# A change to a kernel

A Trainium2 kernel in raw Bass for eight cores. Each change is traced through the code before it is run; then its result is given, and at the end why.

## The inputs

From the reference program:

~~~python
D_MODEL = 1024
BATCH = 32
SEQ = 2048
DEPTH = 1
DEC_BATCH = 32
DEC_SEQ = 32
PAST_LEN = 4096
CHUNK = 64
D_MIX = D_MODEL
D_LRU = D_MIX // 2
D_CONV = D_MIX - D_LRU
LRU_HEADS = 8
LRU_HEAD_DIM = D_LRU // LRU_HEADS
LRU_CONV_W = 4
LRU_C = 8.0
CM_KERNEL = 31
D_FF = ((8 * D_MODEL // 3 + 127) // 128) * 128
N_MOD = 9
EPS = 1e-6
ADA_SCALE = 0.02
kernel_name = "hybrid_rglru_conformer_stream_step"
def setup_inputs(seed: int = 0) -> dict:
    key = jax.random.key(seed)
    ks = jax.random.split(key, 40)
    def nrm(k, shape, scale):
        return jax.random.normal(k, shape, jnp.float32) * scale
    def gain(k, shape):
        return 1.0 + 0.1 * jax.random.normal(k, shape, jnp.float32)
    u = jax.random.uniform(ks[21], (DEPTH, D_LRU), jnp.float32, minval=0.9, maxval=0.999)
    a_base = u ** (1.0 / LRU_C)
    lru_lambda = jnp.log(a_base) - jnp.log1p(-a_base)
    return {
        "x_prompt": nrm(ks[0], (BATCH, SEQ, D_MODEL), 1.0),
        "x_sample": nrm(ks[1], (DEC_BATCH, DEC_SEQ, D_MODEL), 1.0),
        "state_lru_h": nrm(ks[2], (DEPTH, DEC_BATCH, D_LRU), 0.5),
        "state_lru_conv": nrm(ks[3], (DEPTH, DEC_BATCH, LRU_CONV_W - 1, D_LRU), 1.0),
        "state_cm_conv": nrm(ks[4], (DEPTH, DEC_BATCH, CM_KERNEL - 1, D_CONV), 1.0),
        "c_prompt": nrm(ks[5], (BATCH, D_MODEL), 1.0),
        "c_sample": nrm(ks[6], (DEC_BATCH, D_MODEL), 1.0),
        "w_ada": nrm(ks[7], (DEPTH, D_MODEL, N_MOD * D_MODEL), ADA_SCALE),
        "b_ada": nrm(ks[8], (DEPTH, N_MOD * D_MODEL), 0.01),
        "ffn1_g": gain(ks[9], (DEPTH, D_MODEL)),
        "ffn1_wg": nrm(ks[10], (DEPTH, D_MODEL, D_FF), D_MODEL ** -0.5),
        "ffn1_wu": nrm(ks[11], (DEPTH, D_MODEL, D_FF), D_MODEL ** -0.5),
        "ffn1_wd": nrm(ks[12], (DEPTH, D_FF, D_MODEL), D_FF ** -0.5),
        "mix_g": gain(ks[13], (DEPTH, D_MODEL)),
        "w_in": nrm(ks[14], (DEPTH, D_MODEL, 2 * D_LRU + 2 * D_CONV), D_MODEL ** -0.5),
        "lru_conv_w": nrm(ks[15], (DEPTH, LRU_CONV_W, D_LRU), LRU_CONV_W ** -0.5),
        "lru_conv_b": nrm(ks[16], (DEPTH, D_LRU), 0.01),
        "lru_wa": nrm(ks[17], (DEPTH, LRU_HEADS, LRU_HEAD_DIM, LRU_HEAD_DIM), LRU_HEAD_DIM ** -0.5),
        "lru_ba": nrm(ks[18], (DEPTH, D_LRU), 0.01),
        "lru_wx": nrm(ks[19], (DEPTH, LRU_HEADS, LRU_HEAD_DIM, LRU_HEAD_DIM), LRU_HEAD_DIM ** -0.5),
        "lru_bx": nrm(ks[20], (DEPTH, D_LRU), 0.01),
        "lru_lambda": lru_lambda,
        "cm_dw_w": nrm(ks[22], (DEPTH, CM_KERNEL, D_CONV), CM_KERNEL ** -0.5),
        "cm_dw_b": nrm(ks[23], (DEPTH, D_CONV), 0.01),
        "cm_ln_g": gain(ks[24], (DEPTH, D_CONV)),
        "cm_ln_b": nrm(ks[25], (DEPTH, D_CONV), 0.01),
        "out_g_lru": gain(ks[26], (DEPTH, D_LRU)),
        "out_g_conv": gain(ks[27], (DEPTH, D_CONV)),
        "w_out": nrm(ks[28], (DEPTH, D_MIX, D_MODEL), D_MIX ** -0.5),
        "ffn2_g": gain(ks[29], (DEPTH, D_MODEL)),
        "ffn2_wg": nrm(ks[30], (DEPTH, D_MODEL, D_FF), D_MODEL ** -0.5),
        "ffn2_wu": nrm(ks[31], (DEPTH, D_MODEL, D_FF), D_MODEL ** -0.5),
        "ffn2_wd": nrm(ks[32], (DEPTH, D_FF, D_MODEL), D_FF ** -0.5),
        "final_g": gain(ks[33], (D_MODEL,)),
    }
~~~

## The kernel

This version passes the check below. Parts that the changes do not touch are left out, as marked.

~~~python
import contextlib
import numpy as np
import concourse.bass as bass
import concourse.mybir as mybir
from concourse.bass_utils import run_bass_kernel_spmd
F32 = mybir.dt.float32
BF16 = mybir.dt.bfloat16
AF = mybir.ActivationFunctionType
ALU = mybir.AluOpType
NCORES = 8
D = 1024
DFF = 2816
NJ = DFF // 128
DL = 512
SEQ = 2048
DSEQ = 32
NPT = 4 * SEQ
NST = 4 * DSEQ
NTOK = NPT + NST
# ... lines 20 to 26 stand in the diff
        h.append(x)
        i = len(h) - 1
        while i and h[i] < h[(i - 1) >> 1]:
# ... lines 30 to 58 left out
        def f(*a, **kw):
            self.rec.append((name, a, kw))
            return _FakeIns()
        return f
def _esz(ap):
    return 2 if ap.dtype == BF16 else 4
def _free(ap):
    n = 1
    for d in ap.shape[1:]:
        n *= int(d)
    return n
class Bank:
    probe = None
# ... lines 72 to 81 left out
class Prog:
    ENGS = ('pe', 'act', 'dve', 'pool', 'sp')
    TBL = {AF.Sqrt: ('sqrt_and_others',), AF.Silu: ('silu_and_others',),
# ... lines 85 to 91 left out
        self.ops = []
# ... lines 93 to 96 left out
        self.coll = None
        self.free = {'m': [3, 4, 5], 's': [6]}
    def sb(self, name, shape, dt, off):
        return self.nc.alloc_sbuf_tensor_at(name, list(shape), dt, offset=self.base + off)
    def bytes_of(self, ap):
# ... lines 102 to 112 left out
        if rng is None:
            lo = ap.offset * es
            hi = lo + sum(abs(s) * (c - 1) for s, c in dims) * es + es
# ... lines 116 to 130 left out
        for x in starts:
            lo = rng[0] + (e0 + x) * es
            hi = lo + span * es
            toks.update(range(lo // gr, (hi - 1) // gr + 1))
        return [('s' if small else 'S', g) for g in toks], self.quad(p0, dims[0][1])
    def tokens(self, aps):
        d = {}
        for ap in aps:
            if ap.tensor.name not in self.untracked:
                toks, m = self.bytes_of(ap)
                for t in toks:
                    d[t] = d.get(t, 0) | m
        return d.items()
    @staticmethod
    def quad(p0, n):
        m = 0
# ... lines 147 to 159 stand in the diff
        fn(fk)
        idx = len(self.ops)
        outs, ins = [], []
        c = l = 0.0
        tbl = None
        dma = False
        for name, a, kw in fk.rec:
            o1, i1 = [], []
            for i, v in enumerate(a):
                if isinstance(v, bass.AP):
                    (o1 if i == 0 else i1).append(v)
            for k, v in kw.items():
                if isinstance(v, bass.AP):
                    (o1 if k in ('out', 'accum_out') else i1).append(v)
            if kw.get('accum_op') is not None:
                i1.extend(o1)
            dma = name.startswith('dma_start')
# ... lines 177 to 180 left out
            if name == 'activation':
                tbl = self.TBL.get(kw.get('func'), tbl)
        deps = set()
        ops = self.ops
# ... lines 185 to 191 left out
        for t, m in self.tokens(outs):
            e = self.track.setdefault(t, ([], []))
            for w, wm in e[0]:
                if wm & m:
                    deps.add(w)
            for r, rm in e[1]:
                if rm & m:
                    deps.add(r)
            outtok.append((e, m))
        for e, m in outtok:
            kr = [(r, rm & ~m) for r, rm in e[1] if rm & ~m]
            kw_ = [(w, wm & ~m) for w, wm in e[0] if wm & ~m]
            if grp is not None:
                kw_ += [(w, wm & m) for w, wm in e[0] if wm & m and ops[w]['grp'] == grp]
            e[0][:] = kw_ + [(idx, m)]
            e[1][:] = kr
# ... lines 208 to 214 stand in the diff
        return all(need.count(x) <= len(self.free[x]) for x in need)
    def put(self, entry):
        eng, fn, kw, bs = entry
        for b in bs:
            if b.b is None:
                b.b = self.free[b.pool].pop(0)
        self.add(eng, fn, **kw)
        for b in bs:
            b.uses -= 1
            if not b.uses:
                self.free[b.pool].append(b.b)
    def cost(self, eng, name, a, kw, outs, ins):
        out = outs[0] if outs else None
# ... lines 228 to 265 stand in the diff
        n = len(ops)
        bats = {}
        for i, o in enumerate(ops):
            if o['bat'] is not None:
                bats.setdefault(o['bat'], []).append(i)
        for b in bats.values():
            for i in b[1:]:
                ops[b[0]]['deps'] |= {d for d in ops[i]['deps'] if d not in b}
        users = [[] for _ in range(n)]
        ndep = [0] * n
        for i, o in enumerate(ops):
            ndep[i] = len(o['deps'])
            for d in o['deps']:
                users[d].append(i)
# ... lines 280 to 287 left out
        dmafree = 0.0
# ... lines 289 to 296 left out
        while left:
# ... lines 298 to 322 left out
            if e == 'act' and lasttbl is not None:
                i = min(av)
                if not self.fits(ops[i], lasttbl) and st - rt[i] < 3000.0:
# ... lines 326 to 329 left out
                    elif soon:
# ... lines 331 to 334 left out
                        av.append(i)
# ... lines 336 to 339 left out
            o = ops[i]
            c = o['cost']
            if e == 'act' and not self.fits(o, lasttbl):
                c += 1300.0
                lasttbl = o['tbl'][0]
                o['load'] = lasttbl
            tfree[e] = st + c
# ... lines 347 to 353 stand in the diff
            self.order[e].append(i)
            self.gorder.append(i)
            done[i] = 1
            left -= 1
            for u in users[i]:
                if fin > rt[u]:
                    rt[u] = fin
# ... lines 361 to 368 left out
    def fits(o, tbl):
        return o['tbl'] is None or tbl in o['tbl']
    def emit(self, stack):
        nc = self.nc
        ops = self.ops
# ... lines 374 to 396 left out
        for i in self.gorder:
            o = ops[i]
            e = o['eng']
            kn = known[e]
            need = {}
            dneed = {}
            for d in o['deps']:
                p = ops[d]
                if p['dma']:
                    if dknown[e].get(p['sem'], 0) < p['val']:
                        if dneed.get(p['sem'], (0, 0))[0] < p['val']:
# ... lines 408 to 415 left out
            for s, (v, d) in dneed.items():
                dknown[e][s] = v
                o['waits'].append(d)
# ... lines 419 to 421 left out
            for f, d in sorted(need.items(), key=lambda x: -ops[x[1]]['st']):
# ... lines 423 to 426 left out
                o['waits'].append(d)
# ... lines 428 to 445 left out
        def run(en, eng):
            for i in self.order[en]:
                o = ops[i]
                for d in o['waits']:
                    p = ops[d]
                    if p['dma']:
                        eng.wait_ge(dsem[p['sem']], p['val'])
                    else:
                        eng.wait_ge(esem[p['eng']], p['val'])
                if o.get('load'):
                    eng.preload_act_table_set(o['load'])
                ins = o['fn'](eng)
                if o['dma']:
                    ins.then_inc(dsem[o['sem']], 16)
                elif o.get('used'):
                    ins.then_inc(esem[en], 1)
            if en == 'sp':
                for s, v in sorted(dcnt.items()):
                    eng.wait_ge(dsem[s], v)
# ... lines 465 to 477 left out
        def _(e):
            run('sp', e)
def build_program():
    nc = bass.Bass("TRN2", target_bir_lowering=False)
    S = Prog(nc)
    es = contextlib.ExitStack()
    def din(name, shape):
        a = nc.dram_tensor(name, list(shape), F32, kind="ExternalInput").ap()
        S.untracked.add(a.tensor.name)
        return a
    def dout(name, shape):
        a = nc.dram_tensor(name, list(shape), F32, kind="ExternalOutput").ap()
        S.untracked.add(a.tensor.name)
        return a
    def dint(name, shape, dt=F32):
# ... lines 493 to 504 stand in the diff
    wabd = din("wabd", [128, 2 * 4 * 128])
    dstkd = din("dstkd", [128, 16 * 8 * 32])
    cmhd = din("cmhd", [128, 4 * 120])
    lchd = din("lchd", [128, 4 * 16])
    yd = dout("yd", [128, 8 * NTOK])
    o_h = dout("o_h", [128, 4 * NSEQ])
    o_lc = dout("o_lc", [128, 4 * NSEQ * 3])
    o_cm = dout("o_cm", [128, 4 * NSEQ * 30])
    def segs_of(c0, n):
# ... lines 514 to 531 stand in the diff
        home.append((t, c0 - FT[t][0]))
    x1d = [dint("x1_%d" % t, [128, 8 * n]) for t, (c0, n) in enumerate(FT)]
    hmd = [dint("hm_%d" % t, [128, 8 * n], BF16) for t, (c0, n) in enumerate(FT)]
    wguB = dint("wguB", [NJ, 128, 2 * 8 * 128], BF16)
    wddB = dint("wddB", [8, 128, NJ * 128], BF16)
    winB = dint("winB", [16, 128, 8 * 128], BF16)
    woutB = dint("woutB", [128, 8 * D], BF16)
    cud = [dint("cu_%d" % s, [128, 4, 31 + (SEQ if s < 4 else DSEQ)], BF16) for s in range(NSEQ)]
    PS = [es.enter_context(nc.psum_tensor("ps%d" % i, [128, 512], F32)) for i in range(8)]
    for i in range(8):
        S.banks[PS[i].name] = i
    so = [0]
    def small(name, shape, dt):
        n = int(np.prod(shape[1:])) * (2 if dt == BF16 else 4)
# ... lines 546 to 554 left out
    cT = small("cT", [128, 8, NSEQ], BF16)
# ... lines 556 to 563 left out
    S.add('sp', lambda e: e.dma_start(out=cTf[:], in_=cTd.rearrange("p (k s) -> p k s", k=8)))
    S.add('sp', lambda e: e.dma_start(out=badT[:], in_=badd))
    S.add('sp', lambda e: e.dma_start(out=g3T[:], in_=g3d.rearrange("p (k s) -> p k s", k=3)))
    S.add('sp', lambda e: e.dma_start(out=fgT[:], in_=fgd))
    S.add('dve', lambda e: e.memset(ones[:], 1.0))
    for i, v in enumerate((EPS, 1.0, -0.6931471805599453)):
        S.add('dve', lambda e, i=i, v=v: e.memset(epsc[:, i:i + 1], v))
    S.add('act', lambda e: e.activation(out=cT[:], in_=cTf[:], func=AF.Silu))
    W0 = SMALL
    class Lay:
        def __init__(self, off):
            self.off = off
        def __call__(self, name, shape, dt):
            n = int(np.prod(shape[1:])) * (2 if dt == BF16 else 4)
            o = self.off
            self.off += (n + 63) & ~63
            assert S.base + W0 + self.off <= nc.sbuf_usable_end, (name, self.off)
# ... lines 581 to 594 stand in the diff
        bias = badT[:, kk * 8:kk * 8 + 8].unsqueeze(2).to_broadcast([128, 8, 8])
        dst = (AB_B, AB_A, AB_G)[role][:, k3]
        S.add('dve', lambda e: e.tensor_tensor(out=dst, in0=src, in1=bias, op=ALU.add))
        if role == 1:
            S.add('dve', lambda e: e.scalar_tensor_tensor(
                out=dst, in0=dst, scalar=1.0, in1=g3T[:, k3, :].unsqueeze(2).to_broadcast([128, 8, 8]), op0=ALU.add, op1=ALU.mult))
        elif role == 2 and k3 != 1:
            S.add('dve', lambda e: e.tensor_scalar(out=dst, in0=dst, scalar1=0.5, scalar2=None, op0=ALU.mult))
    bid = [0]
    def rstd(out, ps, n):
        bid[0] += 1
        b = bid[0]
        S.add('act', lambda e: e.activation(out=out, in_=ps() if callable(ps) else ps, func=AF.Ln, scale=1.0 / n, bias=epsc[:, 0:1]), bat=b)
        S.add('act', lambda e: e.activation(out=out, in_=out, func=AF.Exp, scale=-0.5), bat=b)
    def hprime(out, x, rs, k3, k, segs):
        for (s, o, n, _) in segs:
# ... lines 611 to 616 left out
    def resid(x, ps, k3, k, segs):
        for (s, o, n, _) in segs:
            S.add('dve', lambda e, s=s, o=o, n=n: e.scalar_tensor_tensor(
                out=x[:, o:o + n], in0=(ps() if callable(ps) else ps)[:, o:o + n], scalar=AB_G[:, k3, k, s:s + 1], in1=x[:, o:o + n],
                op0=ALU.mult, op1=ALU.add))
    def mmg(out, pairs, start=True, stop=True):
        def f(e):
            o = out() if callable(out) else out
            for i, (l, r) in enumerate(pairs):
                x = e.matmul(o, lhsT=l, rhs=r, start=start and i == 0, stop=stop and i == len(pairs) - 1)
            return x
        S.add('pe', f)
    LA = Lay(0)
    Wgu = LA("Wgu", [128, NJ, 2, 8, 128], BF16)
    Wd = LA("Wd", [128, 8, NJ, 128], BF16)
    ACT0 = LA.off
    hT1 = LA("hT1", [128, 8, NT], BF16)
    aT1 = LA("aT1", [128, NJ, NT], BF16)
    XA = [LA("XA%d" % i, [128, 8, NT], F32) for i in range(2)]
    sg1 = [LA("sgA%d" % i, [128, NT], BF16) for i in range(2)]
# ... lines 637 to 644 stand in the diff
    CMZ = S.sb("CMZ", [128, 4, 31], BF16, stg + 1920 + 1024)
    def loadx(t):
        c0, n = FT[t]
        S.add('sp', lambda e: e.dma_start(out=XA[t % 2][:, :, 0:n], in_=kn(xd[:, 8 * c0:8 * (c0 + n)], n)))
    def sumsq(x, k, n, bank, sq):
        q = sq[k % len(sq)]
        S.add('act', lambda e: e.activation(out=q[:, 0:n], in_=x, func=AF.Square))
        mmg(PS[bank][:, 0:n], [(ones[:], q[:, 0:n])], k == 0, k == 7)
    def stats1(t):
        n = FT[t][1]
        for k in range(8):
            sumsq(XA[t % 2][:, k, 0:n], k, n, 6, sq1)
        rstd(rs1[:, 0:n], PS[6][:, 0:n], D)
    def hp1(t):
        for k in range(8):
            hprime(hT1[:, k], XA[t % 2][:, k], rs1, 0, k, segs_of(*FT[t]))
    def hm1(t):
        n = FT[t][1]
        rstd(rs1[:, 0:n], PS[7][:, 0:n], D)
        for k in range(8):
# ... lines 665 to 673 stand in the diff
    S.add('pool', lambda e: e.memset(CMZ[:], 0.0))
    S.add('pool', lambda e: e.memset(CMB[:], 0.0))
# ... lines 676 to 678 left out
    for s in range(4):
        S.add('sp', lambda e, s=s: e.dma_start(out=cud[s][:, :, 0:31], in_=CMZ[:]))
        S.add('sp', lambda e, s=s: e.dma_start(out=cud[4 + s][:, :, 0:31], in_=CMB[:, :, s, :]))
    for a in range(2):
        S.add('dve', lambda e, a=a: e.tensor_scalar(out=der[:, :, a], in0=V5T[:, :, 5 + a], scalar1=0.5, scalar2=None, op0=ALU.mult))
    S.add('act', lambda e: e.activation(out=der[:, :, 2], in_=V5T[:, :, 7], func=AF.Exp, scale=-1.0), bat='d')
    S.add('act', lambda e: e.activation(out=der[:, :, 2], in_=der[:, :, 2], func=AF.Ln, bias=epsc[:, 1:2]), bat='d')
    S.add('dve', lambda e: e.tensor_scalar(out=der[:, :, 3], in0=der[:, :, 2], scalar1=-4.0, scalar2=None, op0=ALU.mult))
# ... lines 687 to 706 stand in the diff
    ps1 = [0, 1, 2, 3, 4]
    def bank1():
        nb[0] += 1
        return PS[ps1[nb[0] % 5]]
    for t in range(NF):
        c0, nt = FT[t]
        X = XA[t % 2]
        for kk in kinds.get(t, ()):
            mod_kind(kk, slab1, 5)
        for j in range(NJ):
            if j == 2 and t > 0:
                hm1(t - 1)
            if j == 3 and t + 1 < NF:
                loadx(t + 1)
            if j == 12 and t + 1 < NF:
                stats1(t + 1)
            if t >= 2 and j % 6 == 5 and casts:
                o, i = casts.pop()
                S.add('pool', lambda e, o=o, i=i: e.dma_start(out=o, in_=i))
            pg, pu = bank1(), bank1()
            mmg(pg[:, 0:nt], [(Wgu[:, j, 0, k, :], hT1[:, k, 0:nt]) for k in range(8)])
            mmg(pu[:, 0:nt], [(Wgu[:, j, 1, k, :], hT1[:, k, 0:nt]) for k in range(8)])
            sj = sg1[j % 2]
            S.add('act', lambda e, pg=pg, sj=sj, nt=nt: e.activation(out=sj[:, 0:nt], in_=pg[:, 0:nt], func=AF.Silu))
            S.add('dve', lambda e, j=j, pu=pu, sj=sj, nt=nt: e.tensor_tensor(
# ... lines 732 to 739 stand in the diff
            sumsq(X[:, m, 0:nt], m, nt, 7, sq1)
            if m % 4 == 3:
# ... lines 742 to 747 stand in the diff
    Wab = LB("Wab", [128, 2, 4, 128], BF16)
    Dst = LB("Dst", [128, 16, 8, 32], BF16)
# ... lines 750 to 755 left out
    TI = LB("TI", [128, 4, MN], F32)
    GL = LB("GL", [128, 4, MN], F32)
# ... lines 758 to 764 stand in the diff
    vq = LB("vq", [128, 4, MN], BF16)
    RS = [LB("RS%d" % i, [128, MN], F32) for i in range(3)]
# ... lines 767 to 769 left out
    Wout = LB("Wout", [128, 8, D], BF16)
# ... lines 771 to 774 left out
    aT2 = LB("aT2", [128, NJ, NT], BF16)
    X2 = [LB("X2_%d" % i, [128, 8, NT], F32) for i in range(2)]
# ... lines 777 to 780 left out
    for m in (0, 2, 12 // 2 * 2, 8, 4, 6, 14, 10):
        S.add('sp', lambda e, m=m: e.dma_start(out=Win[:, m:m + 2], in_=winB[m:m + 2].rearrange("m p (k n) -> p m k n", k=8)))
# ... lines 783 to 793 stand in the diff
    def bankf():
        nf[0] += 1
        return PS[nf[0] % 3]
    def pair(p, nt):
        return p[:].rearrange("p (c n) -> p c n", c=2)[:, :, 0:nt]
    def mixer(i):
        c0, nt = MIX[i]
        t, off = home[i]
        fn = FT[t][1]
        segs = segs_of(c0, nt)
        lx = LX[i % 2]
        lxp = LX[(i - 1) % 2]
        lo = []
        w = 0
        for (s, o, n, b) in segs:
            lo.append(w)
            w += 3 + n
# ... lines 811 to 817 stand in the diff
            elif b == 0:
                S.add('pool', lambda e, w=w: e.memset(lx[:, :, w:w + 3], 0.0))
            else:
                S.add('pool', lambda e, w=w: e.tensor_copy(out=lx[:, :, w:w + 3], in_=lxp[:, :, pl:pl + 3]))
        def ends(s, o, n, b):
            return s >= 4 or b + n == SEQ
        def zmm(p, m, col):
            mmg(lambda: p[:, col:col + nt], [(Win[:, m, k, :], hTm[:, k, 0:nt]) for k in range(8)])
        L = S.coll = []
        for h in range(2):
# ... lines 828 to 830 left out
            for (s, o, n, b), w in zip(segs, lo):
# ... lines 832 to 857 left out
        for c in range(4):
            S.add('act', lambda e, c=c: e.activation(out=TI[:, c, 0:nt], in_=TR[:, c, 0:nt], func=AF.Exp,
                                                     scale=der[:, c, 2:3], bias=der[:, c, 2:3]), bat=bt)
        for c in range(4):
            S.add('act', lambda e, c=c: e.activation(out=TR[:, c, 0:nt], in_=TR[:, c, 0:nt], func=AF.Exp,
                                                     scale=der[:, c, 3:4], bias=der[:, c, 3:4]), bat=bt)
        S.add('act', lambda e: e.activation(out=TI[:, :, 0:nt], in_=TI[:, :, 0:nt], func=AF.Ln, scale=-0.99999988,
                                            bias=epsc[:, 1:2]), bat=bt)
        S.add('act', lambda e: e.activation(out=TI[:, :, 0:nt], in_=TI[:, :, 0:nt], func=AF.Exp, scale=0.5,
                                            bias=epsc[:, 2:3]), bat=bt)
# ... lines 868 to 896 left out
        for h in range(2):
# ... lines 898 to 902 left out
            S.add('act', lambda e, pa=pa: e.activation(out=tC[:, :, 0:nt], in_=pair(pa, nt), func=AF.Tanh, scale=0.5))
            S.add('dve', lambda e, h=h, pv=pv: e.scalar_tensor_tensor(
                out=U[:, 2 * h:2 * h + 2, 0:nt], in0=tC[:, :, 0:nt], scalar=1.0, in1=pair(pv, nt), op0=ALU.add, op1=ALU.mult))
            for (s, o, n, b) in segs:
                S.add('sp', lambda e, h=h, s=s, o=o, n=n, b=b: e.dma_start(
                    out=cud[s][:, 2 * h:2 * h + 2, 31 + b:31 + b + n], in_=U[:, 2 * h:2 * h + 2, o:o + n]))
                if ends(s, o, n, b):
# ... lines 910 to 912 left out
                    S.add('dve', lambda e, h=h, s=s: e.tensor_scalar(
                        out=CMO[s % 2][:, 2 * h:2 * h + 2, :], in0=CMO[s % 2][:, 2 * h:2 * h + 2, :], scalar1=0.5, scalar2=None, op0=ALU.mult))
# ... lines 915 to 942 stand in the diff
        mmg(lambda: z2[:, 0:nt], [(ones[:], vb[:, c, 0:nt]) for c in range(4)])
        mmg(lambda: z2[:, 256:256 + nt], [(ones[:], vq[:, c, 0:nt]) for c in range(4)])
        S.add('act', lambda e: e.activation(out=RS[1][:, 0:nt], in_=z2[:, 0:nt], func=AF.Copy, scale=1.0 / DL))
# ... lines 946 to 951 left out
        S.add('pool', lambda e: e.tensor_tensor(out=V[:, :, 0:nt], in0=V[:, :, 0:nt], in1=bc(RS[1]), op=ALU.subtract))
        S.add('dve', lambda e: e.tensor_tensor(out=V[:, :, 0:nt], in0=V[:, :, 0:nt], in1=bc(RS[2]), op=ALU.mult))
        for c in range(4):
            S.add('act', lambda e, c=c: e.activation(out=V[:, c, 0:nt], in_=V[:, c, 0:nt], func=AF.Silu, scale=vs(c, 40), bias=vs(c, 41)))
        S.add('act', lambda e: e.activation(out=vq[:, :, 0:nt], in_=V[:, :, 0:nt], func=AF.Square))
        z3 = Bank('s')
        mmg(lambda: z3[:, 0:nt], [(ones[:], vq[:, c, 0:nt]) for c in range(4)])
        rstd(RS[1][:, 0:nt], lambda: z3[:, 0:nt], DL)
        for c in range(4):
# ... lines 961 to 966 stand in the diff
            p = bankm()
            for m in (2 * h, 2 * h + 1):
                mmg(lambda p=p, m=m: p[:, 256 * (m % 2):256 * (m % 2) + nt],
                    [(Wout[:, k, m * 128:(m + 1) * 128], MT[:, k, 0:nt]) for k in range(8)])
            for m in (2 * h, 2 * h + 1):
                resid(X[:, m, off:off + nt], lambda p=p, m=m: p[:, 256 * (m % 2):256 * (m % 2) + nt], 1, m, segs)
            q = sq2[h % 2]
            q2 = q[:].rearrange("p (c n) -> p c n", c=2)[:, :, 0:nt]
            S.add('act', lambda e, h=h, q2=q2: e.activation(out=q2, in_=X[:, 2 * h:2 * h + 2, off:off + nt], func=AF.Square))
            mmg(lambda: z4[:, 0:nt], [(ones[:], q2[:, 0, :]), (ones[:], q2[:, 1, :])], h == 0, h == 3)
        rstd(rsX[:, off:off + nt], lambda: z4[:, 0:nt], D)
        S.coll = None
        return P, L, C, E
    def merge(F, ms, fm):
        tot = sum(len(x) for m in ms for x in m)
        iF = iM = 0
        for P, L, C, E in ms:
            for x in P:
                S.put(x)
                iM += 1
            il = ic = ie = 0
            while il < len(L) or ic < len(C) or ie < len(E):
                while iF < len(F) and iF * tot < iM * len(F) * fm:
                    S.put(F[iF])
                    iF += 1
                if il == len(L) and ic == len(C):
                    x = E[ie]
                    ie += 1
                else:
                    l = ic == len(C) or (il < len(L) and il * len(C) <= ic * len(L))
                    if not S.fits_banks(L[il] if l else C[ic]):
                        l = not l
                    if l:
                        x = L[il]
                        il += 1
                    else:
                        x = C[ic]
                        ic += 1
                S.put(x)
                iM += 1
        for x in F[iF:]:
            S.put(x)
    def hp2(t):
        S.coll = r = []
        for k in range(8):
            hprime(hT2[:, k], X2[t % 2][:, k], rsX, 2, k, segs_of(*FT[t]))
        S.coll = None
# ... lines 1014 to 1016 left out
    def ffn2(t):
        c0, nt = FT[t]
        segs = segs_of(c0, nt)
        X = X2[t % 2]
        S.coll = r = []
# ... lines 1022 to 1034 left out
        for m in range(8):
            p = bankf()
            for h in range(2):
                w = rdn[nd[0] % NDN]
                nd[0] += 1
                S.add('sp', lambda e, m=m, h=h, w=w: e.dma_start(out=w[:], in_=kn(wddB[m][:, h * 1408:(h + 1) * 1408], 128)))
                mmg(p[:, 0:nt], [(w[:, j, :], aT2[:, 11 * h + j, 0:nt]) for j in range(11)], h == 0, h == 1)
            resid(X[:, m], p, 2, m, segs)
            sumsq(X[:, m, 0:nt], m, nt, 7, sq2)
        rstd(rsY[:, 0:nt], PS[7][:, 0:nt], D)
        for m in range(8):
            S.add('dve', lambda e, m=m: e.scalar_tensor_tensor(
                out=X[:, m, 0:nt], in0=X[:, m, 0:nt], scalar=fgT[:, m:m + 1], in1=rsY[:, 0:nt], op0=ALU.mult, op1=ALU.mult))
            if m % 4 == 3:
                S.add('sp', lambda e, m=m: e.dma_start(out=kn(yd[:, 8 * c0:8 * (c0 + nt)], nt)[:, m - 3:m + 1, :],
                                                       in_=X[:, m - 3:m + 1, 0:nt]))
# ... lines 1051 to 1057 stand in the diff
        if t + 1 < NF:
            merge(hp2(t + 1), [], 1.0)
    S.add('sp', lambda e: e.dma_start(out=o_h, in_=LHO[:].rearrange("p c v -> p (c v)")))
# ... lines 1061 to 1075 stand in the diff
    v5 = np.concatenate([
        f(inp['lru_conv_w'])[0], f(inp['lru_conv_b']), f(inp['lru_ba']), f(inp['lru_bx']), f(inp['lru_lambda']),
        f(inp['cm_dw_w'])[0], f(inp['cm_dw_b']), f(inp['cm_ln_g']), f(inp['cm_ln_b']),
        f(inp['out_g_lru']), f(inp['out_g_conv'])], axis=0)
    assert v5.shape == (44, DL)
    wab = np.zeros((128, 2, 4, 128), np.float32)
    for a, w in enumerate((f(inp['lru_wa'])[0], f(inp['lru_wx'])[0])):
# ... lines 1083 to 1085 left out
    dst = np.zeros((4, 32, 16, 8, 32), np.float32)
    dw = f(inp['cm_dw_w'])[0]
    for r in range(4):
        for m in range(8):
            if 4 * m + r >= 1:
                for ch in range(32):
# ... lines 1092 to 1098 stand in the diff
        wgu1=gu(inp['ffn1_wg'], inp['ffn1_wu']), wgu2=gu(inp['ffn2_wg'], inp['ffn2_wu']),
        wdd1=down(inp['ffn1_wd']), wdd2=down(inp['ffn2_wd']),
        wind=np.ascontiguousarray(f(inp['w_in'])[0].reshape(8, 128, 16, 128).transpose(2, 1, 0, 3)).reshape(16, 128, 1024),
        woutd=np.ascontiguousarray(f(inp['w_out'])[0].reshape(8, 128, D).transpose(1, 0, 2)).reshape(128, 8 * D),
        v5d=chan(v5), wabd=wab.reshape(128, 1024), dstkd=dst.reshape(128, 16 * 8 * 32),
    )
    xp = f(inp['x_prompt'])
    xs = f(inp['x_sample'])
    sh = f(inp['state_lru_h'])[0]
    slc = f(inp['state_lru_conv'])[0]
    scm = f(inp['state_cm_conv'])[0]
    cp = f(inp['c_prompt'])
    cs = f(inp['c_sample'])
    maps = []
# ... lines 1113 to 1119 stand in the diff
        cv = np.concatenate([cp[s], cs[s]], axis=0)
        m['cTd'] = np.ascontiguousarray(cv.reshape(NSEQ, 8, 128).transpose(2, 1, 0)).reshape(128, 64)
        maps.append(m)
    return maps
def kernel(**inputs):
# ... lines 1125 to 1128 left out
    def back(r, name, n):
        return r[name].reshape(128, 4, NSEQ, n).transpose(2, 3, 1, 0).reshape(NSEQ, n, DL)
    ys = []
# ... lines 1132 to 1139 stand in the diff
    outs = []
    for s in (slice(0, 4), slice(4, 8)):
        outs += [np.ascontiguousarray(np.concatenate([a[s] for a in x], axis=0))[None] for x in (h, lc, cm)]
    return (y_p, y_s, *outs)
~~~

## The check

Each version is built for the chip and then run in the instruction-level simulator with its race detector on. The run must end, and the outputs must be finite and agree with the reference within bounds. A version can fail by a data race, a semaphore race, a deadlock, NaN or inf, wrong values, a read of memory that it has not written, or a refusal by the build. The simulator fills memory that was never written with NaN and refuses most reads of bytes that still belong to an earlier tile.

## Change 1, to the kernel above

~~~diff
--- before.py
+++ after.py
@@ -20,7 +20,11 @@
 NSEQ = 8
 EPS = 1e-6
 NT = 512
+COLS = ([(0, 0, SEQ)] + [(4 + q, SEQ + DSEQ * q, SEQ + DSEQ * (q + 1)) for q in range(4)]
+        + [(i, NST + SEQ * i, NST + SEQ * (i + 1)) for i in range(1, 4)])
 SMALL = 4480
+def _tiles():
+    return ([(512 * i, 512) for i in range(3)] + [(1536, 384), (1920, 256)] + [(2176 + 512 * i, 512) for i in range(12)])
 class Heap:
     @staticmethod
     def push(h, x):
@@ -147,13 +151,13 @@
         for q in range(p0 // 32, (p0 + n - 1) // 32 + 1):
             m |= 1 << q
         return m
-    def add(self, eng, fn, grp=None, cost=None, lat=None, bat=None):
+    def add(self, eng, fn, grp=None, cost=None, lat=None, bat=None, dly=0.0):
         if self.coll is not None:
             Bank.probe = set()
             fn(_FakeEng())
             for b in Bank.probe:
                 b.uses += 1
-            self.coll.append((eng, fn, dict(grp=grp, cost=cost, lat=lat, bat=bat), Bank.probe))
+            self.coll.append((eng, fn, dict(grp=grp, cost=cost, lat=lat, bat=bat, dly=dly), Bank.probe))
             Bank.probe = None
             return None
         fk = _FakeEng()
@@ -208,7 +212,7 @@
         deps.discard(idx)
         if grp is not None:
             deps = {d for d in deps if ops[d]['grp'] != grp}
-        ops.append(dict(eng=eng, fn=fn, deps=deps, dma=dma, grp=grp, cost=cost or c, lat=lat or l, tbl=tbl, bat=bat))
+        ops.append(dict(eng=eng, fn=fn, deps=deps, dma=dma, grp=grp, cost=cost or c, lat=lat or l, tbl=tbl, bat=bat, dly=dly))
         return idx
     def fits_banks(self, entry):
         need = [b.pool for b in entry[3] if b.b is None]
@@ -228,38 +232,37 @@
         n = _free(out) if out is not None else 1
         if name.startswith('dma_start'):
             nb = n * int(out.shape[0]) * max(_esz(out), _esz(ins[0]))
-            return (80.0 if eng == 'sp' else 700.0), 2200.0 + nb / (200.0 if eng == 'sp' else 330.0)
+            return (80.0 if eng == 'sp' else 700.0), 2200.0 + nb / (220.0 if eng == 'sp' else 300.0)
         if eng == 'pe':
-            rhs = kw.get('rhs') if name == 'matmul' else kw.get('identity')
+            rhs = kw.get('rhs')
             nn = _free(rhs)
-            lhs = kw.get('lhsT') if name == 'matmul' else kw.get('in_')
-            m = _free(lhs)
-            c = max(nn / 2.33 + 2.5, 80.0)
-            if rhs.dtype == F32:
-                c *= 4
-            if name == 'matmul' and m <= 32 and int(lhs.shape[0]) == 128 and nn > 64:
+            lhs = kw.get('lhsT')
+            c = max(nn / 2.37 + 2.5, 60.0)
+            if int(_free(lhs)) <= 32 and nn > 64:
                 c = c / 3.3
-            return c, 230.0
+            return c, 240.0
         ps = any(x.tensor.name in self.banks for x in ins)
+        ptr = sum(1 for x in ins if _free(x) == 1 and n > 1)
         if eng == 'act':
-            ptr = sum(1 for k in ('scale', 'bias') if isinstance(kw.get(k), bass.AP))
-            return (55.0 if ps else 95.0) + 0.835 * n + (190.0 if kw.get('accum_out') is not None else 0.0) + 60.0 * ptr, 180.0
+            return (165.0 if ps else 208.0) + 0.8125 * n + 90.0 * ptr, 200.0
         if eng == 'dve':
             two = sum(1 for x in ins if _free(x) > 1) >= 2
-            if name == 'reciprocal':
-                return 70.0 + 6.4 * n, 130.0
             if name == 'tensor_tensor_scan':
-                return 90.0 + 2.5 * n, 130.0
-            if name in ('tensor_tensor', 'scalar_tensor_tensor') or ps:
-                return 70.0 + (1.05 if ps else 1.25) * n, 130.0
+                return 440.0 + 1.9 * n, 170.0
+            if name in ('tensor_tensor', 'scalar_tensor_tensor'):
+                if all(_esz(x) == 2 for x in ins + outs if _free(x) > 1) and not ps:
+                    return 100.0 + 0.55 * n, 170.0
+                return (150.0 if ps else 215.0) + (1.04 if n <= 512 else 1.3) * n, 170.0
+            if name == 'memset':
+                return 100.0 + 0.5 * n, 170.0
             bf = all(_esz(x) == 2 for x in ins + outs if _free(x) > 1)
-            return 80.0 + n * (0.30 if bf else 0.6), 130.0
+            return 170.0 + n * (0.34 if bf else 0.6 if not ptr else 0.9), 170.0
         if eng == 'pool':
             if name == 'tensor_tensor':
-                return 120.0 + 2.4 * n, 130.0
+                return 120.0 + 2.4 * n, 200.0
             if name == 'memset':
-                return 100.0 + 1.0 * n, 130.0
-            return 150.0 + 3.4 * n, 130.0
+                return 100.0 + 1.0 * n, 200.0
+            return 550.0 + 1.0 * n, 200.0
         return 60.0, 0.0
     def schedule(self):
         ops = self.ops
@@ -347,7 +350,7 @@
             if o['dma']:
                 xfer = o['lat'] - 2200.0
                 dmafree = max(dmafree, st + c) + xfer
-                fin = dmafree + 2200.0
+                fin = dmafree + 2200.0 + o['dly']
             else:
                 fin = st + c + o['lat']
             o['st'] = st
@@ -493,12 +496,13 @@
         return nc.dram_tensor(name, list(shape), dt, kind="Internal").ap()
     xd = din("xd", [128, 8 * NTOK])
     cTd = din("cTd", [128, 64])
-    wad = din("wad", [9, 8, 128, 8 * 128])
+    wad = din("wad", [7, 8, 128, 8 * 128])
+    wad0 = din("wad0", [2, 2, 128, 8 * 512])
     badd = din("badd", [128, 72])
     g3d = din("g3d", [128, 24])
     fgd = din("fgd", [128, 8])
-    wgu = [din("wgu%d" % i, [NJ, 128, 2 * 8 * 128]) for i in (1, 2)]
-    wdd = [din("wdd%d" % i, [8, 128, NJ * 128]) for i in (1, 2)]
+    wgu = [din("wgu%d" % i, [NJ // 2, 128, 2 * 2 * 8 * 128]) for i in (1, 2)]
+    wdd = [din("wdd%d" % i, [4, 128, 2 * NJ * 128]) for i in (1, 2)]
     wind = din("wind", [16, 128, 8 * 128])
     woutd = din("woutd", [128, 8 * D])
     v5d = din("v5d", [128, 4 * 44])
@@ -514,18 +518,16 @@
         r = []
         c = c0
         while c < c0 + n:
-            if c < NPT:
-                s, e, b = c // SEQ, (c // SEQ + 1) * SEQ, c // SEQ * SEQ
-            else:
-                q = (c - NPT) // DSEQ
-                s, e, b = 4 + q, NPT + (q + 1) * DSEQ, NPT + q * DSEQ
-            e = min(e, c0 + n)
-            r.append((s, c - c0, e - c, c - b))
+            s, lo, hi = next(x for x in COLS if x[1] <= c < x[2])
+            e = min(hi, c0 + n)
+            r.append((s, c - c0, e - c, c - lo))
             c = e
         return r
-    FT = [(512 * i, 512) for i in range(15)] + [(7680, 384), (8064, 256)]
+    FT = _tiles()
     NF = len(FT)
-    MIX = [(256 * i, 256) for i in range(31)] + [(7936, 128), (8064, 256)]
+    MIX = []
+    for c0, n in FT:
+        MIX += [(c0 + i, min(256, n - i)) for i in range(0, n, 256)]
     home = []
     for c0, n in MIX:
         t = next(i for i, (a, m) in enumerate(FT) if a <= c0 < a + m)
@@ -581,14 +583,18 @@
             return S.sb(name, shape, dt, W0 + o)
     def kn(ap, n):
         return ap.rearrange("p (k n) -> p k n", n=n)
-    def mod_kind(kk, slab, bank):
+    def mod_kind(kk, slab, bank, W=128):
         k3, role = kk // 3, kk % 3
-        for ch in range(8):
-            sl = slab[ch % len(slab)]
-            S.add('pool', lambda e, ch=ch, sl=sl: e.dma_start(out=sl[:], in_=kn(wad[kk, ch], 128)))
-            def mm(e, ch=ch, sl=sl):
-                for k in range(8):
-                    r = e.matmul(PS[bank][:, ch * 8:ch * 8 + 8], lhsT=sl[:, k, :], rhs=cT[:, k, :], start=(k == 0), stop=(k == 7))
+        for i in range(D // W):
+            sl = slab[i % len(slab)]
+            S.add('pool', lambda e, i=i, sl=sl: e.dma_start(out=sl[:], in_=kn(wad0[kk, i] if kk < 2 else wad[kk - 2, i], W)),
+                  dly=0.0 if kk < 2 else 12000.0)
+            def mm(e, i=i, sl=sl):
+                for c in range(W // 128):
+                    ch = i * (W // 128) + c
+                    for k in range(8):
+                        r = e.matmul(PS[bank][:, ch * 8:ch * 8 + 8], lhsT=sl[:, k, c * 128:(c + 1) * 128], rhs=cT[:, k, :],
+                                     start=(k == 0), stop=(k == 7))
                 return r
             S.add('pe', mm)
         src = PS[bank][:, 0:64].rearrange("p (k s) -> p k s", s=8)
@@ -637,8 +643,9 @@
     sq1 = [LA("sqA%d" % i, [128, NT], BF16) for i in range(3)]
     rs1 = LA("rsA", [128, NT], F32)
     slab1 = [LA("slab", [128, 8, 128], BF16)]
-    slab0 = [S.sb("slabA%d" % i, [128, 8, 128], BF16, W0 + ACT0 + 8192 + 22528 + 16384 + i * 2048) for i in range(8)]
-    slab2 = [S.sb("slabB%d" % i, [128, 8, 128], BF16, W0 + ACT0 + 8192 + i * 2048) for i in range(8)]
+    slab0 = [S.sb("slabA%d" % i, [128, 8, 512], BF16, W0 + 90112 + i * 8192) for i in range(2)]
+    slab2 = [S.sb("slabB%d" % i, [128, 8, 512], BF16, W0 + 90112 + 16384 + i * 8192) for i in range(2)]
+    slabC = [S.sb("slabC%d" % i, [128, 8, 128], BF16, W0 + ACT0 + 8192 + 22528 + 16384 + i * 2048) for i in range(8)]
     stg = W0 + ACT0 + 8192 + 16384
     CMH = S.sb("CMH", [128, 4, 120], F32, stg)
     CMB = S.sb("CMB", [128, 4, 4, 31], BF16, stg + 1920)
@@ -665,9 +672,9 @@
             st = sq1[k % 3]
             hprime(st, XA[t % 2][:, k], rs1, 1, k, segs_of(*FT[t]))
             S.add('sp', lambda e, k=k, st=st: e.dma_start(out=kn(hmd[t], n)[:, k, :], in_=st[:, 0:n]))
+    mod_kind(1, slab0, 5, 512)
     loadx(0)
-    mod_kind(1, slab0, 5)
-    mod_kind(0, slab2, 4)
+    mod_kind(0, slab2, 4, 512)
     S.add('sp', lambda e: e.dma_start(out=V5T[:], in_=v5d.rearrange("p (c v) -> p c v", c=4)))
     S.add('sp', lambda e: e.dma_start(out=LCH[:], in_=lchd.rearrange("p (c v) -> p c v", c=4)))
     S.add('sp', lambda e: e.dma_start(out=CMH[:], in_=cmhd.rearrange("p (c v) -> p c v", c=4)))
@@ -687,20 +694,26 @@
     S.add('dve', lambda e: e.tensor_scalar(out=der[:, :, 2], in0=der[:, :, 2], scalar1=-8.0, scalar2=None, op0=ALU.mult))
     stats1(0)
     hp1(0)
-    for j in range(NJ):
-        S.add('pool', lambda e, j=j: e.dma_start(out=Wgu[:, j], in_=wgu[0][j].rearrange("p (u k n) -> p u k n", u=2, k=8)))
-    mod_kind(2, slab1, 5)
-    for m in range(8):
-        S.add('pool', lambda e, m=m: e.dma_start(out=Wd[:, m], in_=kn(wdd[0][m], 128)))
+    def wguload(g):
+        S.add('pool', lambda e: e.dma_start(out=Wgu[:, 2 * g:2 * g + 2],
+                                            in_=wgu[0][g].rearrange("p (j u k n) -> p j u k n", j=2, u=2, k=8)))
+    for g in range(9):
+        wguload(g)
+    mod_kind(2, slabC, 5)
+    for g in range(9, 11):
+        wguload(g)
+    for m in range(4):
+        S.add('pool', lambda e, m=m: e.dma_start(out=Wd[:, 2 * m:2 * m + 2],
+                                                 in_=wdd[0][m].rearrange("p (m j n) -> p m j n", m=2, j=NJ)))
     casts = []
     for m in range(8):
-        casts.append((winB[2 * m:2 * m + 2], wind[2 * m:2 * m + 2]))
+        casts.append((winB[2 * m:2 * m + 2].rearrange("m p x -> (m p) x"), wind[2 * m:2 * m + 2].rearrange("m p x -> (m p) x")))
     for h in range(2):
         casts.append((woutB[:, h * 4096:(h + 1) * 4096], woutd[:, h * 4096:(h + 1) * 4096]))
     for j in range(NJ):
-        casts.append((wguB[j], wgu[1][j]))
+        casts.append((wguB[j], wgu[1][j // 2][:, (j % 2) * 2048:(j % 2 + 1) * 2048]))
     for m in range(8):
-        casts.append((wddB[m], wdd[1][m]))
+        casts.append((wddB[m], wdd[1][m // 2][:, (m % 2) * NJ * 128:(m % 2 + 1) * NJ * 128]))
     casts.reverse()
     kinds = {1: (4, 3), 2: (5,), 4: (7,), 6: (6,), 8: (8,)}
     nb = [0]
@@ -732,8 +745,10 @@
                 out=aT1[:, j, 0:nt], in0=pu[:, 0:nt], in1=sj[:, 0:nt], op=ALU.mult))
         if t + 1 < NF:
             hp1(t + 1)
+        else:
+            tail = S.coll = []
         for m in range(8):
-            p = bank1()
+            p = bank1() if t + 1 < NF else PS[m % 3]
             mmg(p[:, 0:nt], [(Wd[:, m, j, :], aT1[:, j, 0:nt]) for j in range(11)], True, False)
             mmg(p[:, 0:nt], [(Wd[:, m, j, :], aT1[:, j, 0:nt]) for j in range(11, NJ)], False, True)
             resid(X[:, m], p, 0, m, segs_of(c0, nt))
@@ -742,6 +757,7 @@
                 S.add('sp', lambda e, m=m, X=X, nt=nt, t=t: e.dma_start(
                     out=kn(x1d[t], nt)[:, m - 3:m + 1, :], in_=X[:, m - 3:m + 1, 0:nt]))
     hm1(NF - 1)
+    S.coll = None
     assert not casts, len(casts)
     LB = Lay(0)
     Win = LB("Win", [128, 16, 8, 128], BF16)
@@ -758,7 +774,6 @@
     U = LB("U", [128, 4, MN], BF16)
     tC = LB("tC", [128, 2, MN], F32)
     stk = [LB("stk%d" % i, [128, 4, MN + 28], BF16) for i in range(2)]
-    stkL = [S.sb("stkL%d" % i, [128, 4, 396], BF16, W0 + i * 4096) for i in range(2)]
     V = LB("V", [128, 4, MN], F32)
     assert LB.off <= 90112, LB.off
     vb = LB("vb", [128, 4, MN], BF16)
@@ -783,11 +798,14 @@
         if m == 0:
             S.add('pool', lambda e: e.dma_start(out=Wab[:], in_=wabd.rearrange("p (a c n) -> p a c n", a=2, c=4)))
             S.add('pool', lambda e: e.dma_start(out=Dst[:], in_=dstkd.rearrange("p (g m n) -> p g m n", g=16, m=8)))
+    S.coll = tail
     for h in range(2):
         S.add('sp', lambda e, h=h: e.dma_start(out=Wout[:, 4 * h:4 * h + 4, :], in_=kn(woutB[:, h * 4096:(h + 1) * 4096], D)))
+    S.coll = None
     def vs(c, i):
         return V5T[:, c, i:i + 1]
     nf = [0]
+    kc = [0]
     Bank.tensors = PS
     def bankm():
         return Bank('m')
@@ -811,7 +829,6 @@
         pl = MIX[i - 1][1] if i else 0
         P = S.coll = []
         S.add('sp', lambda e: e.dma_start(out=hTm[:, :, 0:nt], in_=kn(hmd[t], fn)[:, :, off:off + nt]))
-        S.add('sp', lambda e: e.dma_start(out=X2[t % 2][:, :, off:off + nt], in_=kn(x1d[t], fn)[:, :, off:off + nt]))
         for (s, o, n, b), w in zip(segs, lo):
             if s >= 4:
                 S.add('pool', lambda e, w=w, q=s - 4: e.tensor_copy(out=lx[:, :, w:w + 3], in_=LCH[:, :, 3 * q:3 * q + 3]))
@@ -915,28 +932,29 @@
                     S.add('sp', lambda e, h=h, s=s: e.dma_start(
                         out=o_cm.rearrange("p (c v) -> p c v", c=4)[:, 2 * h:2 * h + 2, 30 * s:30 * s + 30],
                         in_=CMO[s % 2][:, 2 * h:2 * h + 2, :]))
-        cw = [o + 28 * j for j, (s, o, n, b) in enumerate(segs)]
-        tot = cw[-1] + segs[-1][2]
         for c in range(4):
-            sk = (stk if len(segs) == 1 else stkL)[c % 2]
-            for r in range(4):
-                for (s, o, n, b), w in zip(segs, cw):
-                    S.add('sp', lambda e, c=c, r=r, s=s, n=n, b=b, w=w, sk=sk: e.dma_start(
-                        out=sk[32 * r:32 * r + 32, :, w:w + n + 28],
-                        in_=cud[s].rearrange("(q h) c l -> h q c l", q=4)[:, :, c, b + r:b + r + n + 28]), grp=('k', i, c))
             if len(segs) > 1 or c % 2 == 0:
                 p = bankm()
-            col = 256 * (c % 2) if len(segs) == 1 else 0
-            def conv(e, c=c, p=p, col=col, sk=sk):
-                for m in range(8):
-                    for q in range(4):
-                        x = e.matmul(p[32 * q:32 * q + 32, col:col + tot], lhsT=Dst[:, 4 * c + q, m, :],
-                                     rhs=sk[:, q, 4 * m:4 * m + tot], start=(m == 0), stop=(m == 7))
-                return x
-            S.add('pe', conv)
-            for (s, o, n, b), w in zip(segs, cw):
-                S.add('act', lambda e, c=c, p=p, col=col, o=o, n=n, w=w: e.activation(
-                    out=V[:, c, o:o + n], in_=p[:, col + w:col + w + n], func=AF.Identity, scale=0.5, bias=vs(c, 39)))
+            for gi, (sg, col) in enumerate([(segs, 256 * (c % 2))] if len(segs) == 1 else [(segs[:1], 0), (segs[1:], 256)]):
+                sk = stk[kc[0] % 2]
+                kc[0] += 1
+                cw = [o - sg[0][1] + 28 * j for j, (s, o, n, b) in enumerate(sg)]
+                tot = cw[-1] + sg[-1][2]
+                for r in range(4):
+                    for (s, o, n, b), w in zip(sg, cw):
+                        S.add('sp', lambda e, c=c, r=r, s=s, n=n, b=b, w=w, sk=sk: e.dma_start(
+                            out=sk[32 * r:32 * r + 32, :, w:w + n + 28],
+                            in_=cud[s].rearrange("(q h) c l -> h q c l", q=4)[:, :, c, b + r:b + r + n + 28]), grp=('k', i, c, gi))
+                def conv(e, c=c, p=p, col=col, sk=sk, tot=tot):
+                    for m in range(8):
+                        for q in range(4):
+                            x = e.matmul(p[32 * q:32 * q + 32, col:col + tot], lhsT=Dst[:, 4 * c + q, m, :],
+                                         rhs=sk[:, q, 4 * m:4 * m + tot], start=(m == 0), stop=(m == 7))
+                    return x
+                S.add('pe', conv)
+                for (s, o, n, b), w in zip(sg, cw):
+                    S.add('act', lambda e, c=c, p=p, col=col, o=o, n=n, w=w: e.activation(
+                        out=V[:, c, o:o + n], in_=p[:, col + w:col + w + n], func=AF.Identity, scale=0.5, bias=vs(c, 39)))
         S.add('dve', lambda e: e.tensor_copy(out=vb[:, :, 0:nt], in_=V[:, :, 0:nt]))
         S.add('act', lambda e: e.activation(out=vq[:, :, 0:nt], in_=V[:, :, 0:nt], func=AF.Square))
         z2 = Bank('s')
@@ -961,6 +979,7 @@
             S.add('dve', lambda e, c=c: e.scalar_tensor_tensor(
                 out=MT[:, 4 + c, 0:nt], in0=V[:, c, 0:nt], scalar=vs(c, 43), in1=RS[1][:, 0:nt], op0=ALU.mult, op1=ALU.mult))
         E = S.coll = []
+        S.add('sp', lambda e: e.dma_start(out=X2[t % 2][:, :, off:off + nt], in_=kn(x1d[t], fn)[:, :, off:off + nt]))
         X = X2[t % 2]
         z4 = Bank('s')
         for h in range(4):
@@ -1051,7 +1070,7 @@
         S.coll = None
         return r
     mixes = [[i for i in range(len(MIX)) if home[i][0] == t] for t in range(NF)]
-    merge([], [mixer(i) for i in mixes[0]], 1.0)
+    merge(tail, [mixer(i) for i in mixes[0]], 3.0)
     merge(hp2(0), [], 1.0)
     for t in range(NF):
         merge(ffn2(t), [mixer(i) for i in mixes[t + 1]] if t + 1 < NF else [], 0.9)
@@ -1061,15 +1080,14 @@
     S.emit(es)
     es.close()
     return nc
-def _tiles():
-    return [(512 * i, 512) for i in range(15)] + [(7680, 384), (8064, 256)]
 def _prep_inputs(inp):
     f = lambda a: np.ascontiguousarray(np.asarray(a, dtype=np.float32))
     def gu(g, u):
         a = np.stack([f(g)[0].reshape(8, 128, NJ, 128), f(u)[0].reshape(8, 128, NJ, 128)])
-        return np.ascontiguousarray(a.transpose(3, 2, 0, 1, 4)).reshape(NJ, 128, 2048)
+        return np.ascontiguousarray(
+            a.reshape(2, 8, 128, NJ // 2, 2, 128).transpose(3, 2, 4, 0, 1, 5)).reshape(NJ // 2, 128, 4096)
     def down(w):
-        return np.ascontiguousarray(f(w)[0].reshape(NJ, 128, 8, 128).transpose(2, 1, 0, 3)).reshape(8, 128, NJ * 128)
+        return np.ascontiguousarray(f(w)[0].reshape(NJ, 128, 4, 2, 128).transpose(2, 1, 3, 0, 4)).reshape(4, 128, 2 * NJ * 128)
     def chan(a):
         r = a.shape[0]
         return np.ascontiguousarray(a.reshape(r, 4, 128).transpose(2, 1, 0)).reshape(128, 4 * r)
@@ -1092,7 +1110,8 @@
                     dst[r, ch, :, m, ch] = dw[4 * m + r - 1].reshape(16, 32)[:, ch]
     g3 = np.concatenate([f(inp['ffn1_g']), f(inp['mix_g']), f(inp['ffn2_g'])], axis=0)
     shared = dict(
-        wad=np.ascontiguousarray(f(inp['w_ada'])[0].reshape(8, 128, 9, 8, 128).transpose(2, 3, 1, 0, 4)).reshape(9, 8, 128, 1024),
+        wad=np.ascontiguousarray(f(inp['w_ada'])[0][:, 2 * D:].reshape(8, 128, 7, 8, 128).transpose(2, 3, 1, 0, 4)).reshape(7, 8, 128, 1024),
+        wad0=np.ascontiguousarray(f(inp['w_ada'])[0][:, :2 * D].reshape(8, 128, 2, 2, 512).transpose(2, 3, 1, 0, 4)).reshape(2, 2, 128, 4096),
         badd=np.ascontiguousarray(f(inp['b_ada'])[0].reshape(72, 128).T),
         g3d=np.ascontiguousarray(g3.reshape(3, 8, 128).transpose(2, 0, 1)).reshape(128, 24),
         fgd=np.ascontiguousarray(f(inp['final_g']).reshape(8, 128).T),
@@ -1113,7 +1132,7 @@
     for c in range(NCORES):
         s = slice(4 * c, 4 * c + 4)
         m = dict(shared)
-        x = np.concatenate([xp[s].reshape(NPT, D), xs[s].reshape(NST, D)], axis=0)
+        x = np.concatenate([xp[4 * c], xs[s].reshape(NST, D), xp[4 * c + 1:4 * c + 4].reshape(3 * SEQ, D)], axis=0)
         m['xd'] = np.concatenate([x[a:a + n].reshape(n, 8, 128).transpose(2, 1, 0).reshape(128, 8 * n) for a, n in _tiles()], axis=1)
         m['cmhd'] = chan(scm[s].reshape(120, DL))
         m['lchd'] = chan(np.concatenate([slc[s].reshape(12, DL), sh[s]], axis=0))
@@ -1132,8 +1151,8 @@
     for r in R:
         ys.append(np.concatenate([r['yd'][:, 8 * a:8 * (a + n)].reshape(128, 8, n).transpose(2, 1, 0).reshape(n, D)
                                   for a, n in _tiles()], axis=0))
-    y_p = np.concatenate([y[:NPT].reshape(4, SEQ, D) for y in ys], axis=0)
-    y_s = np.concatenate([y[NPT:].reshape(4, DSEQ, D) for y in ys], axis=0)
+    y_p = np.concatenate([np.concatenate([y[:SEQ], y[SEQ + NST:]], axis=0).reshape(4, SEQ, D) for y in ys], axis=0)
+    y_s = np.concatenate([y[SEQ:SEQ + NST].reshape(4, DSEQ, D) for y in ys], axis=0)
     h = [back(r, 'o_h', 1)[:, 0] for r in R]
     lc = [back(r, 'o_lc', 3) for r in R]
     cm = [back(r, 'o_cm', 30) for r in R]
~~~

### Trace

1. The diff, hunk by hunk.
 - `COLS` is new and `_tiles()` moves to the top with a new list: the sample columns move from the end to 2048..2176.
 - `add` carries `dly`, and only `schedule` uses it, in `fin`. The cost formulas change.
 - `wad` splits into `wad` [7,...] and `wad0` [2,2,128,4096]. `wgu` and `wdd` are packed in pairs.
 - `segs_of`, `FT` and `MIX` are rebuilt.
 - `mod_kind` gains `W`. `slab0` and `slab2` move to 90112, and `slabC` is new.
 - The `Wgu`, `Wd` and cast loads are regrouped.
 - The last tile's down projection and `hm1` are collected into `tail`, on banks 0..2 and 7. The Wout loads are appended to `tail`.
 - `stkL` is gone, and the conv splits into groups at columns 0 and 256.
 - The X2 load moves from P to E. `tail` is merged with mixers 0 and 1. Host packing and unpacking follow.

2. Columns. `_tiles()` gives 0, 512, 1024, (1536,384), (1920,256), then 2176+512i for 12 tiles, ending at 8320 = NTOK, so NF is 17. `COLS` has sequence 0 at 0..2048, samples at 2048+32q, and sequence 1 at 128+2048 = 2176. Tile 4 yields (0,0,128,1920) and four segments of 32 at o = 128, 160, 192, 224. MIX for tile 3 is (1536,256),(1792,128). The mixer at 1920 then has b = 1920 and copies `lxp[:, :, pl:pl + 3]` with pl = 128, the true tail. Tile 5 starts at b = 0 and takes the memset. Host x is `xp[4 * c]`, xs, then the remaining three; the output takes `y[:SEQ]` and `y[SEQ + NST:]`. They agree. The lines carrying the LRU state are left out.

3. Packed weights. `gu` reshapes to (u,k,p,g,j,n) and transposes by (3,2,4,0,1,5) to g,p,j,u,k,n. The device reads `"p (j u k n) -> p j u k n"`. Block j%2 is 2*8*128 = 2048 columns, which the cast into `wguB[j]` slices. `down` gives (m4,p,m2,j,n), read as `"p (m j n) -> p m j n"`; the cast slices 2816 columns. `wad0` is (kk,i,p,k,n) with n = 512, and `wad` starts at `2 * D`, matched by `wad[kk - 2, i]`. The winB cast merges m (stride 128*1024) with p, which is contiguous on both DRAM sides. The 5-D views are contiguous within a partition on both sides, so they need not cost more descriptors. Values are unchanged.

4. `mod_kind(1, slab0, 5, 512)`: i = 0 and 1, c = 0..3, ch = 0..7, output columns 8ch. Each ch group starts and ends before the next, so a start that clears the bank's bits hurts nothing; the Trainium skill (PSUM page) says bits are cleared, not data. `cT` is filled earlier.

5. Slab memory. Wgu is 22*2*8*128*2 = 90112 bytes, and Wd is 90112..135168. slab0 takes 90112..106496 and slab2 106496..122880, both inside Wd. Does the Wd load overwrite them early? The Wd loads are added after both kinds, and `add` collects prior readers by byte range. slabC sits at ACT0+47104, which is XA[1] (8192+22528+16384), 16384 bytes. `loadx(1)` is added at t = 0, j = 3, after kind 2. Bank 5 is reused by kind 2 only behind the reads of kind 1. The three shares close on `deps.add(r)`.

6. Casts: 8+2+22+8 = 40, and t = 2..16 offers j = 5, 11, 17, which is 45 pops. The assert holds, and all are added before `tail`.

7. The tail. At t = 16 the ops go into a list while Python continues. Are closures stale? `mmg`, `resid`, `sumsq` and `rstd` take arguments as locals, and the store binds m, X, nt, t. Each collected call passes AP or tensor objects; `probe` stays empty and `put` takes no bank. Banks 0, 1, 2 and 7 are disjoint from the mixer pools 3, 4, 5 and 6.

8. Is memory overwritten before the tail is added? The Win, Wab and Dst loads are added before it. They lie at 0..43008, inside Wgu, whose last readers (the j loop of t = 16) are already added. The tail reads Wd, aT1, XA[0], sq1 and rs1, all from 90112 upward. `assert LB.off <= 90112` stands after V, so TI, GL, U, tC, stk and V are Wgu bytes. vb, vq and RS end at or below 90112+2048+2048+3072 = 97280, covering at most Wd m = 0 and part of m = 1.

9. The merge: `iF * tot < iM * len(F) * fm` with fm = 3 drains the tail by iM = tot/3, two thirds through mixer 0. The tail holds 8*5+2 ops, then `hm1` and two Wout loads, 70 in all. Wd m = 0 and 1 are the first ten ops, added by about 5% of tot. The write to vb follows all conv ops of C, past half of L and C, far later. MT's conv half follows that. MT and the other buffers on left-out lines between RS and Wout cannot be placed exactly. MT is the product of the gated branches, and its printed half is late.

10. E needs the tail finished, since its X2 load overlaps activation buffers and its matmuls read Wout. It starts after P, L and C. That is past tot/3 if E is at most a third of the mixer. E is 1+4*6+2 = 27 ops. C alone counts about 24 conv ops, 14 for projection and gate, and over 20 after, and L adds more, so the mixer exceeds 81. The tail is drained, Wout included. Where hTm lies is on a left-out line; it is loaded in P, and its place decides whether it touches Wd, so that stays a residual risk.

11. Could the batches now form a cycle? The tail's Ln and Exp touch rs1 and bank 7. The mixer's `bt` batch touches TR and TI in Wgu bytes. No printed tail op depends on a mixer batch member and feeds a later one.

12. Conv groups, tile 4: group 0 has w = 0, tot = 128 and fill 156. Group 1 has cw = 0, 60, 120, 180 and tot = 212. The fills are 60 wide and end at 240; the largest read is 28+212 = 240, all written, inside 284. Output columns 256..468 fit the bank. A single segment of 256 reads 284. `tot=tot` and `p=p` are bound. Does the start of group 1 damage group 0? Group 0 has stopped, and only bits are cleared.

13. Could PE write column 256 while ScalarE reads column 0 of that bank? The skill's PSUM page makes that a collision in one bank and quadrant. The same layout arises for odd c with one segment, so it rests on the tracker's bank tokens. `self.banks` exists, but the token lines are left out. The conv is added without a group key, so refilling a stk slot keeps its reader dependency on the conv two uses back. Within a group, a sample segment shares at most an edge granule with its neighbour if granules are fine; `gr` is left out.

14. X2 in E: the load into X2[t%2] is added before resid reads it, and x1d[0] was stored long before. x1d[16] and hmd[16] are stored in the tail, ahead of tile 16's mixers. `cost` now needs `rhs` for PE; every printed PE op passes it by keyword.

15. Weighing. No printed line yields a fault. The riskiest access is the mixer's writes over Wd bytes while the tail is pending; `merge(tail, ..., 3.0)` with the 90112 assert closes it for every placed buffer. What remains is unseen placement (hTm, MT) and granule size. The forecast is a pass.

Verdict before the run: it passes the check (chance of passing: 86 in 100).

### Result

The version passed the check.

## Why change 1 passed

A near version read memory that it had not written, or went out of bounds:

~~~text
RuntimeError: Attempt to read data for sbuf tensor XA0_61 (id: 24) accessed memory that's potentially conflicting with
  - X2_0_122 (line 104, 
~~~

From that version to this one (the hunks that bear on the fault; 5 others are left out):

~~~diff
--- before.py
+++ after.py
@@ -799,6 +799,8 @@
             S.add('pool', lambda e: e.dma_start(out=Wab[:], in_=wabd.rearrange("p (a c n) -> p a c n", a=2, c=4)))
             S.add('pool', lambda e: e.dma_start(out=Dst[:], in_=dstkd.rearrange("p (g m n) -> p g m n", g=16, m=8)))
+    S.coll = tail
     for h in range(2):
         S.add('sp', lambda e, h=h: e.dma_start(out=Wout[:, 4 * h:4 * h + 4, :], in_=kn(woutB[:, h * 4096:(h + 1) * 4096], D)))
+    S.coll = None
     def vs(c, i):
         return V5T[:, c, i:i + 1]
@@ -828,5 +830,4 @@
         P = S.coll = []
         S.add('sp', lambda e: e.dma_start(out=hTm[:, :, 0:nt], in_=kn(hmd[t], fn)[:, :, off:off + nt]))
-        S.add('sp', lambda e: e.dma_start(out=X2[t % 2][:, :, off:off + nt], in_=kn(x1d[t], fn)[:, :, off:off + nt]))
         for (s, o, n, b), w in zip(segs, lo):
             if s >= 4:
@@ -979,4 +980,5 @@
                 out=MT[:, 4 + c, 0:nt], in0=V[:, c, 0:nt], scalar=vs(c, 43), in1=RS[1][:, 0:nt], op0=ALU.mult, op1=ALU.mult))
         E = S.coll = []
+        S.add('sp', lambda e: e.dma_start(out=X2[t % 2][:, :, off:off + nt], in_=kn(x1d[t], fn)[:, :, off:off + nt]))
         X = X2[t % 2]
         z4 = Bank('s')
~~~

The most breakable place is the deferred tail. At t = 16 the down projection and `hm1(NF - 1)` read `XA[0]`, but their ops are only added inside `merge(tail, ..., 3.0)`, between ops of tile 0's mixers. `add` derives dependencies from ops already added. A new tenant of those bytes that is put before the tail's reads therefore waits for no such read, and the old tile is then read too late. This rule comes from the code.

The near version shows it. Its X2 load stood in `P`, and `merge` puts all of `P` before the first tail op. Its message names a read of XA0 that conflicts with X2_0. Those are `XA[16 % 2]` and tile 0's `X2[0]`.

Here the load opens `E`. E starts only after P, L and C are put, and the test `iF * tot < iM * len(F) * fm` with fm = 3 has emptied the tail once iM reaches tot/3. Tile 0 has two mixers, so that is about two thirds of the first one. E's 27 ops are under a third of it, so every XA0 read is recorded before the X2 load.

The Wout loads are likewise appended to `tail`, behind the reads they might overwrite. Wout's exact offset is not printed.

The trace in hindsight. The forecast was right. Step 10 decided it: E's X2 load "overlaps activation buffers" and comes after the tail has drained, with its 27 ops and the tot/3 limit recounted correctly. Step 15 ranked the Wd bytes as the riskiest access, while the near run broke on XA0 against X2_0, the pair that step 10 had closed. The assert it cites places buffers only through V; vb, vq and RS rest on the merge order of step 9. Steps 9 and 10 left the places of MT and hTm open, and step 13 left the bank tokens and `gr` open, all on left-out lines. The pass shows that none of these fails in the simulator's run; it does not show what the left-out lines say, nor anything about the chip.

To carry over. When ops are collected and added later under a tracker that goes by add order, check every new tenant of the bytes they read: its write must be added after the last deferred read, counted through the merge loop.
